# A change to a kernel

A Trainium2 kernel in Tile. Each change is traced through the code before it is run; then its result is given, and at the end why.

## The inputs

From the reference program:

~~~python
D_MODEL = 2048
BATCH = 1
SEQ = 512
DEPTH = 1
HEAD_DIM = 64
MIX_WIDTH = D_MODEL
N_HEADS_A = (MIX_WIDTH // 2) // HEAD_DIM
N_HEADS_B = (MIX_WIDTH // 2) // HEAD_DIM
WIDTH_A = N_HEADS_A * HEAD_DIM
WIDTH_B = N_HEADS_B * HEAD_DIM
IN_WIDTH = 4 * WIDTH_A + 4 * WIDTH_B
DILATED_CONFIGS = ((128, 1), (512, 4), (2048, 16))
NUM_BUCKETS = 32
T5_MAX_DISTANCE = 1024
GRID_W = 64
NA_ROWS = 8
NA_COLS = 16
NA_COL_BLOCKS = GRID_W // NA_COLS
NA_KEY_COLS = 2 * NA_COLS
DEEPNORM_ALPHA = (2.0 * DEPTH) ** 0.25
DEEPNORM_BETA = (8.0 * DEPTH) ** -0.25
LN_EPS = 1e-5
NEG_INF = -1e30
kernel_name = "hybrid_dilated_neighbourhood_encoder"
_drawn_inputs = setup_inputs
def setup_inputs(seed: int = 0) -> dict:
    key = jax.random.key(seed)
    ks = jax.random.split(key, 7)
    x = jax.random.normal(ks[0], (BATCH, SEQ, D_MODEL), jnp.float32)
    col_scale = np.ones((IN_WIDTH,), np.float32)
    col_scale[2 * WIDTH_A:3 * WIDTH_A] = DEEPNORM_BETA
    col_scale[4 * WIDTH_A + 2 * WIDTH_B:4 * WIDTH_A + 3 * WIDTH_B] = DEEPNORM_BETA
    w_in = (jax.random.normal(ks[1], (DEPTH, D_MODEL, IN_WIDTH), jnp.float32)
            * D_MODEL ** -0.5 * jnp.asarray(col_scale))
    w_out = jax.random.normal(ks[2], (DEPTH, MIX_WIDTH, D_MODEL), jnp.float32) * (MIX_WIDTH ** -0.5 * DEEPNORM_BETA)
    t5_bias = jax.random.normal(ks[3], (NUM_BUCKETS, N_HEADS_A), jnp.float32) * 0.5
    na_rpb = jax.random.normal(ks[4], (DEPTH, N_HEADS_B, 2 * NA_ROWS - 1, 2 * NA_COLS - 1), jnp.float32) * 0.5
    ln_gain = 1.0 + 0.05 * jax.random.normal(ks[5], (DEPTH, D_MODEL), jnp.float32)
    ln_bias = 0.02 * jax.random.normal(ks[6], (DEPTH, D_MODEL), jnp.float32)
    return {"x": x, "w_in": w_in, "w_out": w_out, "t5_bias": t5_bias,
            "na_rpb": na_rpb, "ln_gain": ln_gain, "ln_bias": ln_bias}
def setup_inputs(seed=0):
    import zlib
    import numpy as np
    out = dict(_drawn_inputs(seed))
    spreads = {}
    factors = {'t5_bias': 7.82, 'na_rpb': 6.29, 'ln_bias': 2.785}
    for name, (base, spread) in spreads.items():
        noise = np.random.default_rng([zlib.crc32(name.encode()), seed]).standard_normal(out[name].shape)
        drawn = base * np.exp(spread * noise) if base else spread * noise
        out[name] = __import__('jax').numpy.asarray(drawn.astype(out[name].dtype))
    for name, factor in factors.items():
        out[name] = (out[name] * factor).astype(out[name].dtype)
    return out
~~~

## The kernel

This version passes the check below. Parts that the changes do not touch are left out, as marked.

~~~python
import numpy as np
import concourse.bass as bass
import concourse.tile as tile
from concourse import mybir
F32 = mybir.dt.float32
F32R = mybir.dt.float32r
BF16 = mybir.dt.bfloat16
AF = mybir.ActivationFunctionType
ALU = mybir.AluOpType
D = 2048
S = 512
H = 16
KT = D // 128
PAIRS = 8
RPB = 15 * 31
PADB = 16
RPBW = 16 * RPB + 2 * PADB
ALPHA = 2.0 ** 0.25
EPS = 1e-5
BIG = 1e30
ROW = 1024
WARM = 6
HALF = 256
PROLOGUE = 10
def _buckets(rel):
    half, exact = 16, 8
    n = np.abs(rel)
    large = exact + (np.log(np.maximum(n, 1) / exact) / np.log(1024 / exact) * (half - exact)).astype(np.int64)
    large = np.minimum(large, half - 1)
    return (rel > 0).astype(np.int64) * half + np.where(n < exact, n, large)
def _bucket_rows():
    delta = np.arange(-511, 512)
    n = np.abs(delta)
    mult = (n <= 64) * 1.0 + (n <= 256) * (n % 4 == 0) + (n % 16 == 0)
    rows = np.zeros((33, ROW), np.float32)
    rows[_buckets(delta), np.arange(1023)] = -1.0
    with np.errstate(divide="ignore"):
        rows[32, :1023] = np.where(mult > 0, -np.log(mult), BIG)
    return rows
def _col_masks():
    m = np.full((3, 16, 48), BIG, np.float32)
    for cq in range(16):
        for v, (q0, k0, w) in enumerate(((0, 0, 24), (16, 8, 32), (48, 40, 24))):
            lo = min(max(q0 + cq - 8, 0), 48)
            for j in range(w):
                if lo <= k0 + j < lo + 16:
                    m[v, cq, j] = 0.0
    return np.ascontiguousarray(np.repeat(m.transpose(1, 0, 2), 8, axis=0))
def _view(t, offset, dims):
    return bass.AP(tensor=t.tensor, offset=t.offset + offset, ap=dims)
BLOCKS = (("k", 0), ("q", 0), ("v", 0), ("k", 1), ("q", 1), ("v", 1))
ORDER = [(m % 2, m // 2) for m in range(2 * PAIRS)]
EARLY, MID = 4, 4
AWAKE = 9
BIAS = ((0, 24), (192, 32), (448, 24))
BW = 640
def hybrid_layer(tc, xT, xn, w_in, w_early, w_mid, w_gate, w_out, t5x, brow, rpb, cmask, eye, gain, lbias, out):
    nc = tc.nc
    from contextlib import ExitStack
    with ExitStack() as ctx:
        const = ctx.enter_context(tc.tile_pool(name="const", bufs=1))
        arena = ctx.enter_context(tc.tile_pool(name="arena", bufs=1))
        small = ctx.enter_context(tc.tile_pool(name="small", bufs=4))
        dram = ctx.enter_context(tc.tile_pool(name="dram", bufs=1, space=bass.MemoryType.DRAM))
        pacc = ctx.enter_context(tc.tile_pool(name="pacc", bufs=4, space=bass.MemoryType.PSUM))
        pss = ctx.enter_context(tc.tile_pool(name="pss", bufs=2, space=bass.MemoryType.PSUM))
        pst = ctx.enter_context(tc.tile_pool(name="pst", bufs=2, space=bass.MemoryType.PSUM))
        def f(ap):
            return ap.bitcast(F32)
        def split(raw, hi, lo):
            nc.scalar.activation(hi, raw, AF.Copy)
            nc.vector.tensor_tensor(lo, raw, f(hi), ALU.subtract)
        sizes = {"x": 1024, "s": 2048, "c": 1024, "n": 512, "r": 1024, "h": 1024, "t": 1024, "b": 1152, "u": 1024}
        def slot(tag, dtype=F32, name=None):
            return arena.tile([128, sizes[tag[0]]], dtype, name=name or tag, tag=tag)
        class Ring:
            def __init__(self, *tags):
                self.tags, self.n = tags, 0
            def next(self, name, dtype=F32):
                tag = self.tags[self.n % len(self.tags)]
                self.n += 1
                return slot(tag, dtype, name)
        def bank(pool, name):
            tag = {id(pacc): "acc", id(pss): "sc", id(pst): "pt"}[id(pool)]
            return pool.tile([128, 512], F32, name=name, tag=tag)
        halves = Ring(*(f"h{i}" for i in range(6)))
        ring_b = Ring("b0", "b1")
        def load_split(ring, src, width=1024):
            raw = ring.next("wraw")[:, :width]
            nc.sync.dma_start(raw, src)
            h, l = halves.next("wh", F32R)[:, :width], halves.next("wl", F32R)[:, :width]
            split(raw, h, l)
            return h, l
        calm = arena.tile([128, 512], BF16, name="calm", tag="n0")
        nc.gpsimd.memset(calm, 0.0)
        idle = bank(pss, "sc")
        for _ in range(WARM):
            nc.tensor.matmul(idle, calm[:, 0:128], calm, start=True, stop=True)
        ident = const.tile([128, 128], F32, name="ident")
        eps = small.tile([128, 1], F32, name="eps", bufs=1)
        nc.vector.memset(eps, EPS)
        rows_d = dram.tile([H, 16, ROW], F32, name="rows_d")
        bias_d = dram.tile([H, 128, 560], F32, name="biasa_d"), dram.tile([H, 128, BW], F32, name="biasb_d")
        k_d = [dram.tile([PAIRS, 64, 2, 2, S], F32, name=f"k{g}_d") for g in range(2)]
        q_d = [dram.tile([PAIRS, 2, 64, 2, S], F32, name=f"q{g}_d") for g in range(2)]
        sg_d = dram.tile([2 * PAIRS, 128, S], F32, name="sg_d")
        rc_d = dram.tile([2 * PAIRS, 8, 128], F32, name="rc_d")
        v_d = [dram.tile([PAIRS, 128, 4, 256], F32, name=f"v{g}_d") for g in range(2)]
        def prep_a():
            nc.gpsimd.dma_start(ident, eye)
            bt = ring_b.next("bias")
            t5 = bt[0:33, 1024:1040]
            nc.gpsimd.dma_start(bt[0:33, :ROW], brow)
            nc.gpsimd.dma_start(t5, t5x)
            row = ring_b.next("bias")
            def rows():
                for i in range(2):
                    ps = bank(pst, "pt")
                    nc.tensor.matmul(ps[0:16], t5, bt[0:33, 512 * i:512 * i + 512], start=True, stop=True)
                    nc.scalar.activation(row[0:16, 512 * i:512 * i + 512], ps[0:16], AF.Copy)
                for c in range(16):
                    nc.gpsimd.dma_start(rows_d[:, c], row[0:16, :ROW])
            return rows
        def prep_heads(h0):
            for h in range(h0, h0 + 4):
                bt = ring_b.next("bias")[:, :560]
                for r in range(8):
                    nc.gpsimd.dma_start(bt[16 * r:16 * r + 16],
                                        _view(rows_d, h * 16 * ROW + 463 - 64 * r, [[ROW - 1, 16], [1, 560]]))
                nc.gpsimd.dma_start(bias_d[0][h], bt)
        def prep_b(g):
            held = []
            def rows():
                b0 = slot("b0", F32, "rpbs")
                r = b0[:, :720].rearrange("p (d j) -> p d j", d=15)
                masks = b0[:, 720:864].rearrange("p (v j) -> p v j", v=3)
                held.extend((r, masks))
                nc.gpsimd.dma_start(masks, cmask)
                for c in range(16):
                    nc.gpsimd.dma_start(r[8 * c:8 * c + 8],
                                      _view(rpb, PADB + 8 * g * RPB - 1 + c * (RPBW - 1), [[RPB, 8], [31, 15], [1, 48]]))
            def table(v):
                r, masks = held
                w, o = BIAS[v][1], 16 if v == 0 else 8
                gt = slot("b1", F32, "gt")[:, :15 * w].rearrange("p (d j) -> p d j", d=15)
                nc.gpsimd.tensor_tensor(gt, masks[:, v:v + 1, 0:w].to_broadcast([128, 15, w]), r[:, :, o:o + w],
                                        ALU.subtract)
                held.append(gt.rearrange("p d j -> p (d j)"))
            def write(v):
                at, w = BIAS[v]
                for k in range(8):
                    nc.gpsimd.dma_start(_view(bias_d[1], (1024 * g + 16 * k) * BW + at, [[BW, 16], [128 * BW, 8], [1, 8 * w]]),
                                      held[2][:, w * (7 - k):w * (7 - k) + 8 * w])
                held.pop()
            def both(v):
                write(v - 1)
                table(v)
            return [rows, lambda: None, lambda: table(0), lambda: both(1), lambda: both(2), lambda: write(2)]
        X = [slot(f"x{k}", F32R, f"xk{k}").rearrange("p (s q) -> p s q", s=2) for k in range(KT)]
        A5, A6, A3 = [], [], []
        for tag, n, ops in (("s0", 4, A5), ("s1", 4, A5), ("c0", 2, A6), ("c1", 2, A6),
                            *((f"n{i}", 1, A6) for i in range(4)), *((f"n{i}", 1, A3) for i in range(4, 12))):
            t = slot(tag, F32R, "op").rearrange("p (n s q) -> p n s q", n=n, s=2)
            ops += [t[:, i] for i in range(n)]
        def operand(i, k):
            src, off = {1: (X, 0), 7: (X, HALF), 2: (X, 0), 4: (X, HALF), 5: (A5, 0), 6: (A6, 0), 3: (A3, 0)}[i]
            a = src[k + 8] if i in (2, 4) else src[k]
            return a[:, 0, off:off + HALF], a[:, 1, off:off + HALF]
        temps = Ring("t0", "t1", "t2", "t3")
        vst = Ring("t4", "t5", "u0")
        def store_v(g, ch, half, t, src):
            o = vst.next("vst", F32R).rearrange("p (h e) -> p h e", h=8)
            s = src.rearrange("p (h e) -> p h e", h=8)
            nc.scalar.activation(o[:, :, 0:64], s, AF.Copy)
            nc.vector.tensor_tensor(o[:, :, 64:128], s, f(o[:, :, 0:64]), ALU.subtract)
            for b in range(2):
                at = 4 * ch * 128 * 1024 + 64 * half * 1024 + 256 * (2 * t + b)
                nc.sync.dma_start(_view(v_d[g], at, [[1024, 64], [128 * 1024, 4], [1, 256]]),
                                  f(o.rearrange("p h e -> p (h e)")[64 * b:64 * b + 64]))
        def store_kq(kind, g, ch, half, b, src):
            o = vst.next("kst", F32R)
            hi, lo = o[:, 0:512], o[:, 512:1024]
            if kind == "k":
                split(src, hi, lo)
            else:
                nc.scalar.activation(hi, src, AF.Copy, scale=-0.125)
                nc.vector.scalar_tensor_tensor(lo, src, -0.125, f(hi), op0=ALU.mult, op1=ALU.subtract)
            o = o.rearrange("p (s n q) -> p s n q", s=2, n=2)
            for n in range(2):
                for i in range(2):
                    if kind == "k":
                        to = k_d[g][4 * ch + 2 * b + n][:, :, i]
                        nc.sync.dma_start(to[:, :, HALF * half:HALF * half + HALF], f(o[64 * i:64 * i + 64, :, n]))
                    else:
                        to = q_d[g][4 * ch + 2 * b + n][i].rearrange("c a (b h q) -> c a h b q", b=4, h=2)[:, :, half]
                        for a in range(2):
                            nc.sync.dma_start(to[:, a], f(o[64 * a:64 * a + 64, i, n].rearrange("p (b q) -> p b q", b=4)))
        def turned_out(kind, two, b):
            pt = bank(pst, "pt")
            for n in range(2):
                o = pt[:, HALF * n:HALF * n + HALF]
                c = slice(256 * b + 128 * n, 256 * b + 128 * n + 128)
                for t in range(2):
                    if kind == "k":
                        to = o.rearrange("p (r b c) -> p b r c", r=4, b=4)[:, 2 * t:2 * t + 2]
                    else:
                        to = o[:, 128 * t:128 * t + 128]
                    nc.tensor.transpose(to, two[t][:, c], ident)
            return pt
        def silu(o, acc):
            nc.scalar.activation(o, acc, AF.Tanh, scale=0.5)
            nc.vector.scalar_tensor_tensor(o, o, 1.0, acc, op0=ALU.add, op1=ALU.mult)
        def plain_block(src):
            ring = Ring("r8", "r9", "t4", "t5", "t6", "t7")
            sums = Ring("t0", "t1")
            accs = [bank(pacc, "acc") for _ in range(EARLY)]
            width = 128 * EARLY
            def mms(n, k, w, j, c=slice(0, S)):
                h, l = X[k][:, 0, c], X[k][:, 1, c]
                m = slice(128 * j, 128 * j + 128)
                acc = accs[j][:, c]
                nc.tensor.matmul(acc, w[0][:, m], h, start=n == 0 and c.start == 0, stop=False)
                nc.tensor.matmul(acc, w[0][:, m], l, start=False, stop=False)
                nc.tensor.matmul(acc, w[1][:, m], h, start=False, stop=n == 15)
            raws, last = [], []
            for i in range(8):
                xr = slot(f"r{i}", F32, "xraw")[:, :1024].rearrange("p (s q) -> p s q", s=2)
                raws.append(xr)
                for s in range(2):
                    k, n = i + 8 * s, 2 * i + s
                    if n == 0:
                        raw = ring.next("wraw")
                        w = halves.next("wh", F32R), halves.next("wl", F32R)
                        c0, c1, near, far = slice(0, HALF), slice(HALF, S), slice(0, 256), slice(256, width)
                        warm = small.tile([128, 1], F32, name="warm", bufs=1)
                        with tc.manual_schedule(engines={mybir.EngineType.Activation}):
                            for c in (c0, c1):
                                nc.scalar.dma_start(xr[:, 0, c], xT[0][:, c])
                            nc.scalar.activation(warm, eps, AF.Copy)
                        for c in (near, far):
                            nc.sync.dma_start(raw[:, c], src[0][:, c])
# ... lines 242 to 270 left out
        def combine(k, xr, sums):
            a11, a12 = (xr[:, s, :HALF] for s in range(2))
            c = sums.next("sums")[:, :768].rearrange("p (n q) -> p n q", n=3)
            c2 = late[k // 4][:, k % 4]
            nc.vector.tensor_tensor(c[:, 0:2], xr[:, 0].rearrange("p (n q) -> p n q", n=2), xr[:, :, HALF:], ALU.subtract)
            nc.vector.tensor_tensor(c[:, 2], a11, c[:, 1], ALU.subtract)
            nc.vector.tensor_tensor(c2, a12, c[:, 2], ALU.subtract)
            split(c[:, 1], A5[k][:, 0], A5[k][:, 1])
            split(c[:, 2], A6[k][:, 0], A6[k][:, 1])
            split(c[:, 0], X[k][:, 0, HALF:], X[k][:, 1, HALF:])
# ... lines 281 to 283 left out
        def strassen_block(src, kind, g, hooks):
            base = len(jobs)
            units, tiles = (2, 1) if kind == "s" else (4, 2)
            def load(q, tags):
                def run():
                    for u in range(units):
                        raw = slot(tags[u], F32, "braw")
                        nc.sync.dma_start(raw, src[units * q + u])
                        raws[q].append(raw)
                return run
            raws = {q: [] for q in range(4)}
            def product(i, pool, q, other=None, onto=None):
                accs = [] if onto is None else onto
                first, skip = onto is None, onto is not None
                def add(u):
                    if other is not None:
                        nc.vector.tensor_tensor(raws[q][u], raws[q][u], raws[other][u], ALU.add)
                def high(u):
                    h = halves.next("wh", F32R)
                    nc.scalar.activation(h, raws[q][u], AF.Copy)
                    return h
                def low(u, h):
                    l = halves.next("wl", F32R)
                    nc.vector.tensor_tensor(l, raws[q][u], f(h), ALU.subtract)
                    return h, l
                def run(u, h, l):
                    if u == 0 and first:
                        accs.extend(bank(pool, "acc") for _ in range(tiles))
# ... lines 312 to 335 left out
            def at(product_, u, fn):
                behind.setdefault(base + units * product_ + u, []).append(fn)
            def sub(o, x, y):
                nc.vector.tensor_tensor(o, x, y, ALU.subtract)
            made = {}
            def pair(name):
                if name not in made:
                    t = temps.next(name)
                    made[name] = [t[:, :512], t[:, 512:]]
                return made[name]
# ... lines 346 to 356 left out
            else:
                for q, ahead, i in ((0, 6, 0), (1, 4, 1), (3, 2, 2)):
                    behind.setdefault(base - ahead if base else -4, []).append(load(q, tags[i]))
                at(2, 2, load(2, tags[1]))
            def keep(t):
                nc.scalar.activation(pair("r1")[t], p1[t], AF.Copy)
            def combine_(t):
                r1, u3, w, c22 = (pair(n)[t] for n in ("r1", "u3", "w", "c22"))
                sub(w, r1, p6[t])
                nc.vector.tensor_tensor(u3, p7[t], w, ALU.add)
                sub(c22, p5[t], u3)
            def last(name, t):
                r1, w = pair("r1")[t], pair("w")[t]
                if name == "c11":
                    if kind in "kq":
                        nc.scalar.activation(pair("u3")[t], p1[t], AF.Copy)
                elif name == "c12":
                    sub(r1, p5[t], w)
                elif name == "c21":
                    nc.vector.tensor_tensor(w, p7[t], w, ALU.add)
# ... lines 377 to 381 left out
            def turn_out(name, b):
                outs[name, b] = turned_out(kind, pair(home[name]), b)
            def put(name, ch, half, t):
                o = p1[t] if name == "c11" else pair(home[name])[t]
                if kind == "v":
                    store_v(g, ch, half, t, o)
                    return
                sg = vst.next("sg")[:, :512]
                silu(sg, o)
                for n in range(2):
                    nc.sync.dma_start(sg_d[EARLY + 2 * ch + n][:, HALF * half:HALF * half + HALF], sg[:, HALF * n:HALF * n + HALF])
            for t in range(tiles):
                for n, name, ch, half in ((4, "c22", 1, 1), (5, "c11", 0, 0), (6, "c12", 1, 0), (7, "c21", 0, 1)):
                    at(n, t, lambda t=t, name=name: last(name, t))
                    if kind not in "kq":
                        at(n, t + 1, lambda t=t, name=name, ch=ch, half=half: put(name, ch, half, t))
                        continue
                    at(n, t + 3, lambda t=t, name=name: turn_out(name, t))
                    at(n, t + 4, lambda t=t, name=name, ch=ch, half=half: store_kq(kind, g, ch, half, t, outs.pop((name, t))))
            sets[0], sets[2] = sets[2], sets[0]
        def run_blocks():
            ready = []
            for n in range(-4, len(jobs) + 8):
                if 0 <= n + 3 < len(jobs):
                    jobs[n + 3][0]()
                split_ = 0 <= n + 2 < len(jobs)
                if split_:
                    h = jobs[n + 2][1]()
                for fn in behind.pop(n, ()):
                    fn()
                if split_:
                    ready.append(jobs[n + 2][2](h))
                if 0 <= n < len(jobs):
                    jobs[n][3](*ready.pop(0))
        plain_block(w_early)
        hooks = {0: [lambda: None, prep_a()] + [lambda h=h: prep_heads(h) for h in range(0, 16, 4)], 2: prep_b(0), 3: prep_b(1)}
        for i, (kind, g) in enumerate(BLOCKS):
            strassen_block(w_in[16 * i:16 * i + 16], kind, g, iter(hooks.get(i, ())))
            if i == 0:
                for k in range(8):
                    behind.setdefault(4 + k, []).append(lambda k=k: split(late[k // 4][:, k % 4], A3[k][:, 0], A3[k][:, 1]))
            if i == 3:
                strassen_block(w_mid, "s", None, iter(()))
        with tc.manual_schedule(engines={mybir.EngineType.PE, mybir.EngineType.DVE, mybir.EngineType.Activation}):
            run_blocks()
        back = slot("s0", F32, "xback").rearrange("p (k q) -> p k q", k=8)
        for k in range(8):
            nc.sync.dma_start(back[:, k], xT[2 * k][:, HALF:])
            split(back[:, k], X[k][:, 0, HALF:], X[k][:, 1, HALF:])
        sg_out, sg_ring, rc_ring, y_ring = Ring("n6"), Ring("n8", "n9"), Ring("n10", "n11"), Ring("n5", "n7")
        stream = [w_gate[i] for i in range(2 * (2 * PAIRS - EARLY - MID))] + [w_out[8 * dc + u] for dc in range(4) for u in range(4)]
        raw_ring, raws, ready = Ring("r8", "r9", "c0", "c1"), [], []
        step, tasks = [-PROLOGUE], {}
        held = []
        def later(k, fn, dve=False):
            tasks.setdefault(step[0] + k, []).append((fn, dve))
        def prepare():
            while stream and len(raws) < 4:
                raws.append(raw_ring.next("wraw"))
                nc.sync.dma_start(raws[-1], stream.pop(0))
            if not raws:
                return
            raw = raws.pop(0)
            h, l = halves.next("wh", F32R), halves.next("wl", F32R)
            ready.append((h, l))
            later(1, lambda: nc.scalar.activation(h, raw, AF.Copy))
            later(2, lambda: nc.vector.tensor_tensor(l, raw, f(h), ALU.subtract), True)
        def next_weight():
            prepare()
            return ready.pop(0)
        s_ring, p_ring = Ring("n0", "n1"), Ring("n2", "n3", "n4")
        orders = "p (h b q) -> p b h q", "p (b h q) -> p b h q"
        def gate_unit(j):
            acc = bank(pacc, "acc")
            for u in range(2):
                wh, wl = next_weight()
                for n, (w, s) in enumerate(((wh, 0), (wh, 1), (wl, 0))):
                    for k in range(8):
                        nc.tensor.matmul(acc, w[:, k * 128:k * 128 + 128], X[8 * u + k][:, s],
                                         start=u == 0 and n == 0 and k == 0, stop=u == 1 and n == 2 and k == 7)
                        yield
            sg = sg_out.next("sgo")
            def second():
                nc.vector.scalar_tensor_tensor(sg, sg, 1.0, acc, op0=ALU.add, op1=ALU.mult)
                nc.gpsimd.dma_start(sg_d[j], sg)
            later(0, lambda: nc.scalar.activation(sg, acc, AF.Tanh, scale=0.5))
            later(1, second, True)
        lows = []
        for i in range(2):
            ql = slot(f"t{4 * i + 3}", F32R, "ql").rearrange("p (a n) -> p a n", a=2)
            nc.gpsimd.memset(f(ql), 0.0)
            lows.append(ql)
        def load_kq(i):
            g, j = ORDER[i]
            t0 = 4 * (i % 2)
            kt = slot(f"t{t0}", F32R, "k").rearrange("p (a n) -> p a n", a=2)
            qt = slot(f"t{t0 + 1}", F32R, "q").rearrange("p (a n) -> p a n", a=2)
            ql = lows[i % 2]
            nc.sync.dma_start(f(kt.rearrange("p a n -> p (a n)")), k_d[g][j].rearrange("c s a q -> (c s) (a q)"))
            nc.sync.dma_start(f(qt.rearrange("p a n -> p (a n)")), _view(q_d[g], j * 256 * S, [[2 * S, 64], [0, 2], [1, 2 * S]]))
            nc.sync.dma_start(f(ql[0:128:2].rearrange("p a n -> p (a n)")), q_d[g][j][1].rearrange("c a q -> c (a q)"))
            loaded[i] = qt, ql, kt
        def load_v(i):
            g, j = ORDER[i]
            vv = slot(f"t{4 * (i % 2) + 2}", F32R, "vv").rearrange("p (b e) -> p b e", b=4)
            if g == 0:
                nc.sync.dma_start(f(vv.rearrange("p b e -> p (b e)")), v_d[g][j].rearrange("p b e -> p (b e)"))
            else:
                at = j * 128 * 1024
                for p0, c0, n, col, blk in ((0, 0, 4, 8, 0), (64, 0, 3, 0, 1), (64, 3, 1, 0, 0)):
                    nc.sync.dma_start(f(vv[p0:p0 + 64, c0:c0 + n].rearrange("p b e -> p (b e)")),
                                      _view(v_d[g], at + 1024 * col + 256 * blk,
                                            [[16 * 1024, 8], [1024, 8], [1, 256 * n]]))
            vs[i] = vv.rearrange("p b (h e) -> p b h e", h=2)
        def load_sg(i):
            sgs[i] = sg_ring.next("sg")
            nc.sync.dma_start(sgs[i], sg_d[i])
        def softmax(sc, bias, n, grp, i, col, to=0, p=None):
            s = s_ring.next("s")
            p = p_ring.next("p") if p is None else p
            mn = small.tile([128, 1], F32, name="mn", tag="mn")
            if col == 0:
                dens[i] = small.tile([128, 8], F32, name="den", tag="den")
            den = dens[i][:, col:col + 1]
            flat = (s[:, :n], sc[:, :n])
            if grp == 1:
                flat = (t.rearrange("p (r c) -> p r c", r=8) for t in flat)
            nc.vector.tensor_tensor_reduce(*flat, bias, 1.0, 3e38, ALU.add, ALU.min, mn)
            order, c = "p (r b c) -> p b r c", 8 if grp else 16
            def exponent():
                nc.scalar.activation(p[:, to:to + n].rearrange("p (b r c) -> p b r c", r=8, c=c),
                                     s[:, :n].rearrange(order, r=8, c=c), AF.Exp, bias=mn, scale=-1.0, accum_out=den)
            return p, exponent
        COLS = ((0, 24), (8, 32), (24, 32), (40, 24))
        loaded, vs, biases, probs, turned, dens, sgs, yt, rcs = {}, {}, {}, {}, {}, {}, {}, {}, {}
        def head(h):
            g, j = ORDER[h // 2]
            return g, h // 2, h % 2, 2 * j + h % 2
        two, outers = [slot(f"b{i}", F32, "biases") for i in range(2)], []
        for t in two:
            outers.append((t[:, 640:896], t[:, 896:1152]))
            nc.gpsimd.memset(t[:, 640:704], 0.0)
            nc.gpsimd.memset(t[:, 1088:1152], 0.0)
        def load_bias(h):
            g, _, _, hg = head(h)
            bias = two[h % 2]
            n = BW if g else 560
            nc.sync.dma_start(bias[:, :n], bias_d[g][hg])
            biases[h] = bias
        def scores(n):
            h, b = divmod(n, 4)
            g, i, a, _ = head(h)
            qt, ql, kt = loaded[i]
            cols = slice(128 * b, 128 * b + 128)
            sc = bank(pss, "sc")
            o, ko = sc, kt[:, a]
            if g:
                rows = "p (r w) -> p r w"
                c0, w = COLS[b]
                o = sc[:, :8 * w].rearrange(rows, r=8)
                ko = ko.rearrange(rows, r=8)[:, :, c0:c0 + w]
            nc.tensor.matmul(o, qt[:, a, cols], ko, start=True, stop=False)
            nc.tensor.matmul(o, ql[:, a, cols], ko, start=False, stop=True)
            if g == 0:
                p, exponent = softmax(sc, biases[h][:, 48 - 16 * b:560 - 16 * b], 512, 0, i, 4 * a + b)
                probs[n] = p, 4
                return exponent
            at = BIAS[(0, 1, 1, 2)[b]][0]
            outer = {0: (64, outers[h % 2][0]), 3: (0, outers[h % 2][1])}
            p, exponent = softmax(sc, biases[h][:, at:at + 8 * w].rearrange(rows, r=8), 8 * w, 1, i, 4 * a + b,
                                  *outer.get(b, ()))
            probs[n] = p, 2
            return exponent
        def turn(n):
            h, b = divmod(n, 4)
            p, nch = probs.pop(n)
            if b == 0:
                turned[h] = slot("s0", F32R, "th"), slot("s1", F32R, "tl")
            pt = bank(pst, "pt").rearrange("p (k q) -> p k q", k=4)
            for k in range(nch):
                nc.tensor.transpose(pt[:, k], p[:, k * 128:k * 128 + 128], ident)
            if head(h)[0] == 0:
                th, tl = (t.rearrange("p (k q) -> p k q", k=4)[:, :, 128 * b:128 * b + 128] for t in turned[h])
            else:
                th, tl = (t[:, 256 * b:256 * b + 256].rearrange("p (k q) -> p k q", k=2) for t in turned[h])
            nc.scalar.activation(th, pt[:, :nch], AF.Copy)
            nc.vector.tensor_tensor(tl, pt[:, :nch], f(th), ALU.subtract)
        near = ((0, 0, 256, 128), (2, 256, 512, 640), (1, 128, 384, 384), (3, 0, 512, 0))
        full = tuple((k, 0, 512, 512 * k) for k in range(4))
        def values(h):
            g, i, a, _ = head(h)
            vv = vs[i]
            pv = bank(pss, "pv")
            parts = near if g else full
            for m, src in enumerate(turned.pop(h)):
                for n, (kc, q0, q1, at) in enumerate(parts):
                    o, w = pv[:, q0:q1], src[:, at:at + q1 - q0]
                    if g and kc == 3:
                        o = pv.rearrange("p (b q) -> p b q", b=4)[:, 0::3]
                        w = src[:, 0:1024].rearrange("p (s q) -> p s q", s=8)[:, 0::7]
                    nc.tensor.matmul(o, vv[:, kc, a], w, start=m == 0 and n == 0, stop=m == 1 and n == 3)
            if a == 0:
                yt[i] = y_ring.next("y")
            me, other = slice(64 * a, 64 * a + 64), slice(64 - 64 * a, 128 - 64 * a)
            return pv[me], pv[other], yt[i][me], tmp[me]
        def share(i):
            turn8 = bank(pst, "pt")[0:8, 0:128]
            nc.tensor.transpose(turn8, dens[i], ident)
            rc = rc_ring.next("rc")
            def send():
                nc.scalar.activation(row, turn8, AF.Copy)
                nc.gpsimd.dma_start(rc_d[i], row)
                for a in range(2):
                    nc.gpsimd.dma_start(rc[64 * a:64 * a + 64], _view(rc_d, 1024 * i + 512 * a, [[0, 64], [1, 512]]))
                rcs[i] = rc
            later(0, send)
        def gate(i):
            yp = yt[i].rearrange(orders[1], b=4, h=2)
            nc.vector.tensor_tensor(yp, yp, sgs[i].rearrange(orders[0], b=4, h=2), ALU.mult)
        def gated(i):
            y = yt[i]
            t = slot(y_tags[i], F32R, "yk").rearrange("p (s q) -> p s q", s=2)
            yk.append(t)
            later(0, lambda: nc.vector.tensor_tensor(y, y, rcs[i], ALU.mult), True)
            later(1, lambda: nc.scalar.activation(t[:, 0], y, AF.Copy, scale=0.5))
            later(2, lambda: nc.vector.scalar_tensor_tensor(t[:, 1], y, 0.5, f(t[:, 0]), op0=ALU.mult, op1=ALU.subtract), True)
        y_tags = [f"r{i}" for i in range(8)] + [f"x{i}" for i in range(6)] + ["x14", "x15"]
        yk, z = [], []
        st = [small.tile([128, 4 + i // 3, 6], F32, name=f"st{i}", tag=f"st{i}", bufs=1) for i in range(4)]
        def out_load(ring, dc, u):
            return load_split(ring, w_out[dc * 8 + u])
        def out_mms(acc, t, u, wh, wl, first, last, part=slice(0, 512)):
            c = slice(t * 128, t * 128 + 128)
            for kk in range(2):
                k = 2 * u + kk
                wk = slice(kk * 512 + part.start, kk * 512 + part.stop)
                for n, (s, w) in enumerate(((0, wh), (1, wh), (0, wl))):
                    nc.tensor.matmul(acc[:, part], yk[k][:, s, c], w[:, wk], start=first and kk == 0 and n == 0,
                                     stop=last and kk == 1 and n == 2)
                    yield
        def keep(t, to, acc):
            if t % 2:
                nc.vector.tensor_copy(to, acc)
            else:
                nc.scalar.activation(to, acc, AF.Copy)
        def out_first(dc):
            if dc % 2 == 0:
                for t in range(4):
                    z[t].append(slot(f"x{6 + 2 * t + dc // 2}", F32, f"z{t}").rearrange("p (s q) -> p s q", s=2))
            accs = [bank(pacc, "acc") for _ in range(4)]
            for u in range(4):
                wh, wl = next_weight()
                for t in range(4):
                    yield from out_mms(accs[t], t, u, wh, wl, u == 0, u == 3)
                    if u == 3:
                        later(0, lambda t=t: keep(t, z[t][dc // 2][:, dc % 2], accs[t]), t % 2 == 1)
        def fillers():
            for j in range(EARLY + MID, 2 * PAIRS):
                yield from gate_unit(j)
            z.extend([] for _ in range(4))
            for dc in range(4):
                yield from out_first(dc)
        tmp, row = (lambda t: (t[:, :512], t[0:8, 512:640]))(slot("u0", F32, "tmp"))
        filler = fillers()
        def fill(n):
            for _ in range(n):
                next(filler, None)
        def close():
            for fn, dve in tasks.pop(step[0], ()):
                if dve and 5 <= step[0] < 128 and step[0] % 4 == 1:
                    held.append(fn)
                else:
                    fn()
            step[0] += 1
        load_kq(0)
        load_bias(0)
        load_v(0)
        engines = {mybir.EngineType.PE, mybir.EngineType.SP, mybir.EngineType.DVE, mybir.EngineType.Activation}
        with tc.manual_schedule(engines=engines):
            prepare()
            for _ in range(3):
                close()
            while step[0] < 0:
                fill(7)
                close()
            for n in range(136):
                b, i = n % 4, n // 8
                mixing = n % 4 == 2 and 6 <= n <= 130
                amount = ((8, 6, 1, 6) if n < 64 else (8, 7, 1, 7))[b]
                if b == 0 and n < 124:
                    load_bias(n // 4 + 1)
                if n % 8 == 0 and n < 120:
                    load_kq(i + 1)
                if n % 8 == 4 and n < 128:
                    if n < 120:
                        load_v(i + 1)
                    load_sg(i)
                exponent = scores(n) if n < 128 else None
                while held:
                    held.pop(0)()
                if mixing:
                    if exponent:
                        exponent()
                    mine, theirs, y, t = values(n // 4 - 1)
                    nc.scalar.activation(t, theirs, AF.Copy)
                    nc.vector.tensor_tensor(y, mine, t, ALU.add)
                    fill(amount)
                else:
                    fill(amount // 2)
                if 2 <= n < 130:
                    turn(n - 2)
                if not mixing:
                    if exponent:
                        exponent()
                    fill(amount - amount // 2)
                if n >= 8 and n % 8 == 0:
                    later(0, lambda i=i: nc.vector.reciprocal(dens[i - 1], dens[i - 1]), True)
                if n >= 8 and n % 8 == 1:
                    share(i - 1)
                if n >= 8 and n % 8 == 4:
                    later(0, lambda i=i: gate(i - 1), True)
                if n % 8 == 1 and 2 <= i < 2 * PAIRS:
                    gated(i - 2)
                if n % 8 == 7 and i >= 2 * PAIRS - 1:
                    gated(i - 1)
                close()
            while tasks:
                close()
            fill(400)
            while tasks:
                close()
        z = [[zt[i // 2][:, i % 2] for i in range(4)] for zt in z]
        gb, bb = [], []
        for tiles, src, first in ((gb, gain, 0), (bb, lbias, 6)):
            for i in range(4):
                t = slot(f"n{first + i}", F32, "gain")
                nc.sync.dma_start(t, _view(src, 512 * i, [[0, 128], [1, 512]]))
                tiles.append(t)
        xl = {}
        def load_x(i):
            for t in range(4):
                if t % 2 == 0:
                    two = slot(f"s{t // 2}", F32, "xl").rearrange("p (t q) -> p t q", t=2)
                xl[t, i] = two[:, t % 2]
                nc.sync.dma_start(xl[t, i], xn[128 * t:128 * t + 128, 1024 * i:1024 * i + 1024])
        def residual(dc, t):
            xs = xl[t, dc // 2][:, 512 * (dc % 2):512 * (dc % 2) + 512]
            nc.vector.scalar_tensor_tensor(z[t][dc], xs, ALPHA, z[t][dc], op0=ALU.mult, op1=ALU.add)
        def finish(dc, t, acc, part=slice(0, 512), n=None):
            nc.vector.tensor_tensor(z[t][dc][:, part], acc[:, part], z[t][dc][:, part], ALU.add)
            nc.vector.bn_stats(st[t][:, dc if n is None else n], z[t][dc][:, part])
        def norm(t):
            mv = small.tile([128, 2], F32, name="mv", tag="mv")
            rs = small.tile([128, 1], F32, name="rs", tag="rs")
            nm = small.tile([128, 1], F32, name="nm", tag="nm")
            def centre(i):
                zt = z[t][i]
                nc.vector.scalar_tensor_tensor(zt, zt, mv[:, 0:1], gb[i], op0=ALU.subtract, op1=ALU.mult)
            def rescale(i):
                zt = z[t][i]
                nc.vector.scalar_tensor_tensor(zt, zt, rs, bb[i], op0=ALU.mult, op1=ALU.add)
                nc.sync.dma_start(out[t * 128:t * 128 + 128, 512 * i:512 * i + 512], zt)
            nc.vector.bn_aggr(mv, st[t])
            nc.scalar.activation(rs, mv[:, 1:2], AF.Sqrt, bias=eps)
            centre(1)
            nc.vector.reciprocal(rs, rs)
            if t == 2:
                rescale(1)
# ... lines 750 to 752 left out
                return
            nc.vector.scalar_tensor_tensor(nm, mv[:, 0:1], -1.0, rs, op0=ALU.mult, op1=ALU.mult)
            rescale(1)
            zt = z[t][0]
# ... lines 757 to 763 left out
        def shift_rows():
            raw, parts = slot("u0", F32, "lnraw"), slot("h0", F32R, "lnparts")
            for i, src in enumerate((gain, lbias)):
                nc.sync.dma_start(raw[:, 12 * i:12 * i + 12].rearrange("p (c j) -> p c j", c=3),
                                  _view(src, 0, [[4, 128], [512, 3], [1, 4]]))
            split(raw[:, :24], parts[:, :24], parts[:, 24:48])
            groups = slot("h1", F32R, "lnrows"), slot("h2", F32R, "lnrows")
            groups = groups[0][:, :512], groups[0][:, 512:], groups[1][:, :512]
            for r, at in enumerate((0, 24, 0, 12, 36)):
                for c in range(3):
                    nc.sync.dma_start(f(groups[c][r:r + 1]), f(parts[:, at + 4 * c:at + 4 * c + 4]))
            return groups
        def last_norm(rows):
            t = 3
            mv = small.tile([128, 2], F32, name="mv", tag="mv")
            rs = small.tile([128, 1], F32, name="rs", tag="rs")
            nm = small.tile([128, 1], F32, name="nm", tag="nm")
            nc.vector.bn_aggr(mv, st[t])
            nc.scalar.activation(rs, mv[:, 1:2], AF.Sqrt, bias=eps)
            def centre(i):
                zt = z[t][i]
                nc.vector.scalar_tensor_tensor(zt, zt, mv[:, 0:1], gb[i], op0=ALU.subtract, op1=ALU.mult)
            queues = [nc.sync, nc.scalar]
            def rescale(i, part, by):
                zt = z[t][i][:, part]
                nc.vector.scalar_tensor_tensor(zt, zt, rs, by, op0=ALU.mult, op1=ALU.add)
                queue = queues.pop(0)
                queues.append(queue)
                queue.dma_start(out[384:512, 512 * i + part.start:512 * i + part.stop], zt)
# ... lines 793 to 813 left out
        for dc in range(2):
# ... lines 815 to 830 left out
        nms = small.tile([128, 8], F32R, name="nms", bufs=1)
        nc.gpsimd.memset(f(nms), 1.0)
        wts = {}
        for dc in (2, 3):
# ... lines 835 to 867 left out
    def wide(m, c):
        a = m[:, :, c:c + 512].reshape(8, 2, 128, 512)
        return a.transpose(0, 2, 1, 3).reshape(8, 128, 1024)
    def narrow(c):
        a = w[:, :, c:c + 128].reshape(2, 8, 128, 128)
        return a.transpose(0, 2, 1, 3).reshape(2, 128, 1024)
# ... lines 874 to 879 left out
        half = [w[8 * i:8 * i + 8, :, c + 512 * j:c + 512 * j + 512].reshape(4, 2, 128, 512) for i in range(2) for j in range(2)]
# ... lines 881 to 889 left out
def kernel(x, w_in, w_out, t5_bias, na_rpb, ln_gain, ln_bias):
# ... lines 891 to 896 left out
    arrays = {
# ... lines 898 to 906 left out
        "rpb": np.tile(np.pad(na_rpb.reshape(-1), PADB), (16, 1)),
# ... lines 908 to 914 left out
    aps = {n[3:]: nc.dram_tensor(n, a.shape, mybir.dt.from_np(a.dtype), kind="ExternalInput").ap()
           for n, a in arrays.items()}
    out = nc.dram_tensor("out_0", (S, D), F32, kind="ExternalOutput").ap()
# ... lines 918 to 923 left out
~~~

## The check

Each version is built for the chip and then run in the instruction-level simulator with its race detector on. The run must end, and the outputs must be finite and agree with the reference within bounds. A version can fail by a data race, a semaphore race, a deadlock, NaN or inf, wrong values, a read of memory that it has not written, or a refusal by the build. The simulator fills memory that was never written with NaN and refuses most reads of bytes that still belong to an earlier tile. Tile gives a tile its slot at its first write; tiles of one tag take their slots in the order in which the code first writes them, while other ready work may be reordered; a deadlock over slots is found when the kernel is built.

## Change 1, to the kernel above

~~~diff
--- before.py
+++ after.py
@@ -102,7 +102,7 @@
         rows_d = dram.tile([H, 16, ROW], F32, name="rows_d")
         bias_d = dram.tile([H, 128, 560], F32, name="biasa_d"), dram.tile([H, 128, BW], F32, name="biasb_d")
         k_d = [dram.tile([PAIRS, 64, 2, 2, S], F32, name=f"k{g}_d") for g in range(2)]
-        q_d = [dram.tile([PAIRS, 2, 64, 2, S], F32, name=f"q{g}_d") for g in range(2)]
+        q_d = [dram.tile([PAIRS, 2, 128, S], F32, name=f"q{g}_d") for g in range(2)]
         sg_d = dram.tile([2 * PAIRS, 128, S], F32, name="sg_d")
         rc_d = dram.tile([2 * PAIRS, 8, 128], F32, name="rc_d")
         v_d = [dram.tile([PAIRS, 128, 4, 256], F32, name=f"v{g}_d") for g in range(2)]
@@ -192,9 +192,8 @@
                         to = k_d[g][4 * ch + 2 * b + n][:, :, i]
                         nc.sync.dma_start(to[:, :, HALF * half:HALF * half + HALF], f(o[64 * i:64 * i + 64, :, n]))
                     else:
-                        to = q_d[g][4 * ch + 2 * b + n][i].rearrange("c a (b h q) -> c a h b q", b=4, h=2)[:, :, half]
-                        for a in range(2):
-                            nc.sync.dma_start(to[:, a], f(o[64 * a:64 * a + 64, i, n].rearrange("p (b q) -> p b q", b=4)))
+                        to = q_d[g][4 * ch + 2 * b + n][i].rearrange("c (b h q) -> c h b q", b=4, h=2)[:, half]
+                        nc.sync.dma_start(to, f(o[:, i, n].rearrange("p (b q) -> p b q", b=4)))
         def turned_out(kind, two, b):
             pt = bank(pst, "pt")
             for n in range(2):
@@ -430,12 +429,14 @@
             split(back[:, k], X[k][:, 0, HALF:], X[k][:, 1, HALF:])
         sg_out, sg_ring, rc_ring, y_ring = Ring("n6"), Ring("n8", "n9"), Ring("n10", "n11"), Ring("n5", "n7")
         stream = [w_gate[i] for i in range(2 * (2 * PAIRS - EARLY - MID))] + [w_out[8 * dc + u] for dc in range(4) for u in range(4)]
-        raw_ring, raws, ready = Ring("r8", "r9", "c0", "c1"), [], []
+        raw_ring, raws, ready, lows_due = Ring("r8", "r9", "c0", "c1"), [], [], []
         step, tasks = [-PROLOGUE], {}
         held = []
         def later(k, fn, dve=False):
             tasks.setdefault(step[0] + k, []).append((fn, dve))
         def prepare():
+            while lows_due:
+                lows_due.pop(0)()
             while stream and len(raws) < 4:
                 raws.append(raw_ring.next("wraw"))
                 nc.sync.dma_start(raws[-1], stream.pop(0))
@@ -445,7 +446,15 @@
             h, l = halves.next("wh", F32R), halves.next("wl", F32R)
             ready.append((h, l))
             later(1, lambda: nc.scalar.activation(h, raw, AF.Copy))
-            later(2, lambda: nc.vector.tensor_tensor(l, raw, f(h), ALU.subtract), True)
+            def low():
+                if low in held:
+                    held.remove(low)
+                if not done:
+                    nc.vector.tensor_tensor(l, raw, f(h), ALU.subtract)
+                    done.append(True)
+            done = []
+            lows_due.append(low)
+            later(2, low, True)
         def next_weight():
             prepare()
             return ready.pop(0)
@@ -478,8 +487,8 @@
             qt = slot(f"t{t0 + 1}", F32R, "q").rearrange("p (a n) -> p a n", a=2)
             ql = lows[i % 2]
             nc.sync.dma_start(f(kt.rearrange("p a n -> p (a n)")), k_d[g][j].rearrange("c s a q -> (c s) (a q)"))
-            nc.sync.dma_start(f(qt.rearrange("p a n -> p (a n)")), _view(q_d[g], j * 256 * S, [[2 * S, 64], [0, 2], [1, 2 * S]]))
-            nc.sync.dma_start(f(ql[0:128:2].rearrange("p a n -> p (a n)")), q_d[g][j][1].rearrange("c a q -> c (a q)"))
+            nc.sync.dma_start(f(qt), _view(q_d[g], j * 256 * S, [[S, 64], [0, 2], [64 * S, 2], [1, S]]))
+            nc.sync.dma_start(f(ql[0:128:2]), q_d[g][j][1].rearrange("(a c) q -> c a q", a=2))
             loaded[i] = qt, ql, kt
         def load_v(i):
             g, j = ORDER[i]
@@ -602,11 +611,18 @@
             y = yt[i]
             t = slot(y_tags[i], F32R, "yk").rearrange("p (s q) -> p s q", s=2)
             yk.append(t)
-            later(0, lambda: nc.vector.tensor_tensor(y, y, rcs[i], ALU.mult), True)
-            later(1, lambda: nc.scalar.activation(t[:, 0], y, AF.Copy, scale=0.5))
-            later(2, lambda: nc.vector.scalar_tensor_tensor(t[:, 1], y, 0.5, f(t[:, 0]), op0=ALU.mult, op1=ALU.subtract), True)
+            def divide():
+                nc.vector.tensor_tensor(y, y, rcs[i], ALU.mult)
+                later(0, high)
+            def high():
+                nc.scalar.activation(t[:, 0], y, AF.Copy, scale=0.5)
+                held.insert(0, low)
+            def low():
+                nc.vector.scalar_tensor_tensor(t[:, 1], y, 0.5, f(t[:, 0]), op0=ALU.mult, op1=ALU.subtract)
+                split_y.add(i)
+            held.insert(0, divide)
         y_tags = [f"r{i}" for i in range(8)] + [f"x{i}" for i in range(6)] + ["x14", "x15"]
-        yk, z = [], []
+        yk, z, split_y = [], [], set()
         st = [small.tile([128, 4 + i // 3, 6], F32, name=f"st{i}", tag=f"st{i}", bufs=1) for i in range(4)]
         def out_load(ring, dc, u):
             return load_split(ring, w_out[dc * 8 + u])
@@ -614,6 +630,7 @@
             c = slice(t * 128, t * 128 + 128)
             for kk in range(2):
                 k = 2 * u + kk
+                assert k in split_y
                 wk = slice(kk * 512 + part.start, kk * 512 + part.stop)
                 for n, (s, w) in enumerate(((0, wh), (1, wh), (0, wl))):
                     nc.tensor.matmul(acc[:, part], yk[k][:, s, c], w[:, wk], start=first and kk == 0 and n == 0,
@@ -646,9 +663,12 @@
         def fill(n):
             for _ in range(n):
                 next(filler, None)
+        def behind_min(n):
+            for _ in range(min(n, len(held))):
+                held.pop(0)()
         def close():
             for fn, dve in tasks.pop(step[0], ()):
-                if dve and 5 <= step[0] < 128 and step[0] % 4 == 1:
+                if dve and 0 <= step[0] < 134:
                     held.append(fn)
                 else:
                     fn()
@@ -667,7 +687,7 @@
             for n in range(136):
                 b, i = n % 4, n // 8
                 mixing = n % 4 == 2 and 6 <= n <= 130
-                amount = ((8, 6, 1, 6) if n < 64 else (8, 7, 1, 7))[b]
+                amount = ((5, 6, 4, 6) if n < 64 else (6, 7, 4, 6))[b]
                 if b == 0 and n < 124:
                     load_bias(n // 4 + 1)
                 if n % 8 == 0 and n < 120:
@@ -677,25 +697,27 @@
                         load_v(i + 1)
                     load_sg(i)
                 exponent = scores(n) if n < 128 else None
-                while held:
-                    held.pop(0)()
                 if mixing:
                     if exponent:
                         exponent()
+                    behind_min(2)
+                    fill(2)
                     mine, theirs, y, t = values(n // 4 - 1)
                     nc.scalar.activation(t, theirs, AF.Copy)
                     nc.vector.tensor_tensor(y, mine, t, ALU.add)
-                    fill(amount)
+                    fill(amount - 2)
                 else:
-                    fill(amount // 2)
+                    fill(2)
                 if 2 <= n < 130:
                     turn(n - 2)
+                if b == 3 or n >= 134:
+                    behind_min(99 if n >= 134 else 1 if len(held) < 4 else 2)
                 if not mixing:
                     if exponent:
                         exponent()
-                    fill(amount - amount // 2)
+                    fill(amount - 2)
                 if n >= 8 and n % 8 == 0:
-                    later(0, lambda i=i: nc.vector.reciprocal(dens[i - 1], dens[i - 1]), True)
+                    later(0, lambda i=i: nc.vector.reciprocal(dens[i - 1], dens[i - 1]))
                 if n >= 8 and n % 8 == 1:
                     share(i - 1)
                 if n >= 8 and n % 8 == 4:
@@ -705,11 +727,11 @@
                 if n % 8 == 7 and i >= 2 * PAIRS - 1:
                     gated(i - 1)
                 close()
-            while tasks:
-                close()
-            fill(400)
-            while tasks:
-                close()
+            for n in (0, 400):
+                fill(n)
+                while tasks or held:
+                    behind_min(99)
+                    close()
         z = [[zt[i // 2][:, i % 2] for i in range(4)] for zt in z]
         gb, bb = [], []
         for tiles, src, first in ((gb, gain, 0), (bb, lbias, 6)):
~~~

### Trace

1. The hunks, in order.
   - `q_d` becomes `[PAIRS, 2, 128, S]`, with the same byte count.
   - `store_kq` writes q in one DMA over 128 partitions.
   - `prepare` gains `lows_due`; the weight low becomes `low()` with a `done` flag. This touches the `h0..h5` halves and the raw ring.
   - `load_kq` reads q with new strides into `qt` and `ql`.
   - `gated` becomes a chain `divide`, `high`, `low` through `held`, with `split_y`; `out_mms` asserts on it. This touches `y_ring`, `rc_ring` and the `yk` slots.
   - `behind_min` is added, and `close` now holds every DVE task for steps 0 to 133.
   - The main loop has new amounts and pops `held` only at some steps. The reciprocal is no longer a held task. The tail loop changes. This touches the `acc` tag of `pacc` (4 PSUM banks).

2. The q layout. The element was `[i][c][a][q]` and is now `[i][64a+c][q]`. The store source `o[:, i, n]` has partition 64a+c and shape [128, 4, 64]; the destination `"c (b h q) -> c h b q"` at `half` is also [128, 4, 64]. The load has pair offset j·256·S = j·2·128·512, with c at stride S, a copy of 2, a at 64·S, and q. It fills partition 2c+s, then a, then q, which is what `qt` held before. `ql[0:128:2]` gets [64, 2, 512] from `(a c) q -> c a q`. The counts agree at 131072 and 65536, and names and bytes match. This closes on the index arithmetic.

3. Weight lows. Could `low()` run before `h` is written? `h` is written at the close one step after `prepare`. A weight serves 24 matmuls and a step fills at most 7, so the next `prepare` is at least 3 steps later. `while lows_due: lows_due.pop(0)()` runs before `ready.pop(0)` and before a raw is reloaded, so low always precedes its matmul. A held copy is removed, and a copy still in `tasks` finds `done` set. This closes.

4. Filler counts. The prologue gives 7·7 = 49. For n < 64 there are 16 groups of 5+6+4+6 = 21, which is 336. Gate units take 8·48 = 384. So at the start of n = 64 exactly one out matmul (m = 1) has been issued. From n = 64 a group is 6, 7, 4, 6, so m = 1+23g at n = 64+4g. Each step is split as `fill(2)`, then the rest.

5. `assert k in split_y`. k = 7 is first asked for at m = 76, at n = 76 (m 71..76). `gated(7)` runs at n = 73, divide is popped at 74, high runs at close 74, and low is popped at 75. It is in time. k = 0..6 are earlier. `y` of item k is last read at 8k+19 for k up to 13, and its slot is rewritten at 8k+22. These close.

6. The `acc` slots now depend on when held DVE tasks are popped. Pops happen at n%4 == 2 (two, from n = 6) and at n%4 == 3 (`1 if len(held) < 4 else 2`). Is `second` of the last gate unit issued before the fourth bank of `out_first(0)` is needed (m = 19, n = 67)?
   - From n = 52, with the list empty there, the list is empty again at n = 63.
   - `second` is appended at close 64 and divide is inserted at 65. At n = 66 both are popped. m = 19 comes at n = 67, so this handover closes.

7. Next handover: `out_first(1)` needs the four banks of `out_first(0)`. `keep` for t = 0 and 2 runs on ScalarE at the close; for t = 1 and 3 it goes into `held`. Following `held` by hand:
   - Close 66 gives [ylow, low1]. n = 67 pops ylow. At n = 68 `prepare` (m = 25) removes low1; gate(7) is appended.
   - n = 70 pops the gate. Low25 is appended at close 70 and popped at 71.
   - n = 73 inserts divide, popped at 74. Close 74 gives [ylow, low49]. n = 75 pops ylow. At n = 76 `prepare` (m = 73) removes low49; gate(8) is appended.
   - n = 78 pops gate(8). m goes 84..87, so the request of m = 85 schedules keep(1) at close 78, behind low73: [low73, keep1].
   - n = 79 has length 2, so one pop: low73. keep1 stays.
   - n = 80 issues m 94..99; the request of m = 97 schedules keep(3). Close 80 gives [keep1, keep3].
   - n = 81 issues m 100..106, and `gated(8)` inserts divide: [divide, keep1, keep3].

8. Does m = 103 (n = 81), the first write of the new `accs[1]`, hang? If slots rotate, it waits on keep1, which is traced at n = 82 after `scores(82)` and its `tensor_tensor_reduce`. That would already be a cycle. If any free bank is taken, the banks of keep(0) and keep(2) (closes 77 and 79) serve m = 97 and m = 103. The question must therefore be settled at the last bank.

9. Under the free-bank reading:
   - n = 82 pops divide and keep1; m 107..110 follow, and m = 109 takes keep1's bank.
   - Close 82 appends low97, then `high` inserts ylow: [ylow, keep3, low97].
   - n = 83: `fill(2)` issues m = 111, 112. Length 3 is below 4, so one pop: ylow. Then `fill(4)` issues m = 113..116, and m = 115 is the first write of the new `accs[3]`.
   - All four `acc` banks are then taken: three by `out_first(1)`, one by the old `accs[3]`, whose reader keep3 is not yet traced. Its next chance is n = 86.

10. The order that results. PE, DVE and Activation stand in `manual_schedule`, so each keeps the written order. On PE, m = 115 precedes `scores(84)`. On DVE, the `tensor_tensor_reduce` of n = 84 precedes keep3. Matmul 115 waits for keep3 to release the bank, keep3 stands behind the reduce of 84, and that reduce needs `scores(84)`, which stands behind matmul 115. The Trainium skill's PSUM page gives 8 banks; `pacc` 4, `pss` 2 and `pst` 2 use all of them, so there is no spare. The cycle is closed.

11. Remaining places. In the old code `while held` emptied the list each step after `scores`, so a keep waited at most one step. The tail is sound: `gated(15)` inserts divide at n = 135, and `while tasks or held` runs divide, high and low in three rounds. The reciprocal at the close of 8i precedes `share` at 8i+1.

12. Ranking. The q layout, the weight lows and the y asserts hold. The certain fault is the `acc` bank handover between dc = 0 and dc = 1: met at m = 103 under rotation and at m = 115 under any free choice. The forecast is a deadlock over slots, found when the kernel is built.

Verdict before the run: it deadlocks (chance of passing: 6 in 100).

### Result

The version deadlocked.

~~~text
DeadlockException: Deadlock detected!
Tile wraw_8790 (needed by I-8791, InstDMACopy from kernel.py::90) is waiting for a slot of tag 'b0' of pool 'arena' (bufs=1); all of that tag's slots are held by biases_4966.
Tile wraw_8820 (needed by I-8821, InstDMACopy from kernel.py::90) is waiting for a slot of tag 'b1' of pool 'arena' (bufs=1); all of that tag's slots are held by biases_4967.
Tile lnraw_8928 (needed by I-8930, InstDMACopy from kernel.py::789) is waiting for a slot of tag 'u0' of pool 'arena' (bufs=1); all of that tag's slots are held by tmp_4976.
Tile acc_7264 (needed by I-7357, InstMatmult from kernel.py::636) is waiting for a slot of tag 'acc' (without tag= or offset=, a tile's tag is its name) of pool 'pacc' (bufs=4); all of that tag's slots are held by acc_6789, acc_7261, acc_7262, acc_7263.
Tile wraw_7386 (needed by I-7387, InstDMACopy from kernel.py::442) is waiting for a slot of tag 'r9' of pool 'arena' (bufs=1); all of that tag's slots are held by wraw_6925.
If the tiles on a line above must be live at the same time, raise bufs= for their tag or give some of them another tag.
  line 940, in kernel: with tile.TileContext(nc, schedule_with_timeline_sim=True) as tc:
~~~

## Trying a fix

Steps 9 and 10 found this fault: `acc_7264`, needed by I-7357, is m = 115's bank; `acc_6789` is the old `accs[3]` awaiting keep3, and `acc_7261` to `acc_7263` are the new three. The repair must issue each `keep` at its own close, not through `held`.

~~~diff
--- before.py
+++ after.py
@@ -652,5 +652,5 @@
                     yield from out_mms(accs[t], t, u, wh, wl, u == 0, u == 3)
                     if u == 3:
-                        later(0, lambda t=t: keep(t, z[t][dc // 2][:, dc % 2], accs[t]), t % 2 == 1)
+                        later(0, lambda t=t: keep(t, z[t][dc // 2][:, dc % 2], accs[t]))
         def fillers():
             for j in range(EARLY + MID, 2 * PAIRS):
~~~

Each keep now follows its last matmul at the close of the same step. The last keep is scheduled at m = 97 and the fourth new bank is written at m = 115, 18 matmuls later, while a step issues at most 7. Fewer held entries may mean one pop instead of two, but divide and ylow enter at the front and at most one weight low waits. Slots do not grow. A fault hidden after n = 83 remains the risk. Chance of passing: 86 in 100.

The patched version was refused by the build.

~~~text
ValueError: Unable to balance aps with more than 3 dims for APs q_4978 and q0_d_92 with shapes [128, 2, 1, 512] and [64, 2, 2, 512]; aps [[1024, 128], [512, 2], [1, 1], [1, 512]] and [[512, 64], [0, 2], [32768, 2], [1, 512]]
  Generated at kernel.py:490
  line 940, in kernel: with tile.TileContext(nc, schedule_with_timeline_sim=True) as tc:
~~~

### A second try, on top of the first

The deadlock is gone, and a refusal that it hid now shows. The message names the q load at line 490: `qt` as [128, 2, 1, 512] against `q0_d` as [64, 2, 2, 512]. Change 1 moved the halves `a` to a step of 64·S = 32768, so `[1, 2 * S]` became `[64 * S, 2], [1, S]`. With 64 rows and the repeat `[0, 2]`, the source needs four dims, and none merge; the builder balances three. Step 2 compared only counts and addresses. A repair has to give each DMA one `a`: source [64, 2, 512] at offset `a * 64 * S`, destination `qt[:, a]` of [128, 512], equal at 65536 elements. The `ql` load and the q store already have three dims on each side. Restoring the old DRAM layout would undo the single store.

~~~diff
--- before.py
+++ after.py
@@ -488,5 +488,6 @@
             ql = lows[i % 2]
             nc.sync.dma_start(f(kt.rearrange("p a n -> p (a n)")), k_d[g][j].rearrange("c s a q -> (c s) (a q)"))
-            nc.sync.dma_start(f(qt), _view(q_d[g], j * 256 * S, [[S, 64], [0, 2], [64 * S, 2], [1, S]]))
+            for a in range(2):
+                nc.sync.dma_start(f(qt[:, a]), _view(q_d[g], j * 256 * S + a * 64 * S, [[S, 64], [0, 2], [1, S]]))
             nc.sync.dma_start(f(ql[0:128:2]), q_d[g][j][1].rearrange("(a c) q -> c a q", a=2))
             loaded[i] = qt, ql, kt
~~~

Each load now pairs a two-dim destination with a three-dim source, the form that the original q load had, so it should balance. Both halves of `qt` are written before the scores read them, and partition 2c+s still receives row 64a+c. One more DMA per item enters the SP order and uses no further slot. The remaining risk is a value or race fault that the refusal hid, chiefly in the delayed `held` tasks. Chance of passing: 87 in 100.

The patched version passed the check.

The run confirms the two patches together; neither deadlock nor refusal remains, though the patched version was not run on a chip. They cure both faults. Given up: deferring the odd keeps; q's single load. Two claims overreach: "must issue each `keep` at its own close" (a pop before the matmul that waits for its bank, at each handover, serves too) and "has to give each DMA one `a`" (one DMA per repeated copy also has three dims).

## Why change 1 failed

`close` puts every task marked `dve` at steps 0 to 133 into `held`, and `behind_min` empties that list only partly. The rule comes from the code and the first message: with `bufs=4`, the reader that releases a bank must not stand, in its own engine's order, behind an instruction that waits, through the in-order engines, on the write needing that bank. In the first kernel `while held` emptied the list every step.

The second rule comes from the build's refusal: a DMA whose access patterns need more than three dims after balancing is refused, even where counts and addresses agree. The first kernel kept the two halves of a row `c` adjacent, so `[1, 2 * S]` covered both and the load had three dims.

On a chip. The build stops while the instructions are being ordered, so no program exists and nothing reaches a chip.

The trace in hindsight. The forecast was right about the deadlock. Step 9 decided it, and step 10 closed the cycle. The counts recompute: 49 + 336 − 384 = 1, 23 per later group, matmul 115 at n = 83, next pop at n = 86.

Step 2 has the right addresses, but they did not settle whether the load builds, so step 12's "The q layout" among what holds is too wide. The refusal showed only once the deadlock was gone.

One side claim is false. Step 11 says the tail runs "divide, high and low in three rounds". It takes two: `divide` and `high` in the first, since `close` follows `behind_min`, and `low` in the second.

Step 6 starts from "with the list empty there" without showing it. Recounting from n = 44 gives an empty list at n = 52 and at n = 63, so the premise holds.

The message settles step 8's doubt for free slots: three new tiles hold banks, so matmul 103 was not the stop.

To carry over. When copies that free PSUM banks are moved into a queue that is popped only in part, simulate that queue step by step. Each copy must stand, in its own engine's order, before any instruction that depends, through the in-order engines, on the write waiting for its bank. When a DRAM layout changes, also count the dims that each DMA needs after merging: matching addresses are not enough.
